# A change to a kernel

A Trainium2 kernel in Tile. Each change is traced through the code before it is run; then its result is given, and at the end why.

## The inputs

From the reference program:

~~~python
D_MODEL = 1024
BATCH = 1
SEQ = 1024
DEPTH = 1
HEAD_DIM = 64
N_HEADS_DIL = 8
N_HEADS_SB = 8
D_DIL = N_HEADS_DIL * HEAD_DIM
D_SB = N_HEADS_SB * HEAD_DIM
D_MIX = D_DIL + D_SB
DILATION_PATTERNS = ((128, 1), (512, 4), (2048, 16))
SB_BLOCK = 128
N_GROUPS = 4
EXPERTS_PER_GROUP = 8
N_EXPERTS = N_GROUPS * EXPERTS_PER_GROUP
TOP_K = 2
D_FF_EXPERT = D_MODEL // 2
MOE_BLOCK = 128
NORM_EPS = 1e-6
kernel_name = "hymba_dilated_stickbreak_hmoe_block"
_drawn_inputs = setup_inputs
def setup_inputs(seed: int = 0) -> dict:
    key = jax.random.key(seed)
    ks = jax.random.split(key, 16)
    d = D_MODEL
    def nrm(k, shape, std):
        return jax.random.normal(k, shape, jnp.float32) * std
    return {
        "x": nrm(ks[0], (BATCH, SEQ, d), 1.0),
        "c": nrm(ks[1], (BATCH, d), 1.0),
        "w_ada": nrm(ks[2], (DEPTH, d, 6 * d), 0.5 * d ** -0.5),
        "b_ada": nrm(ks[3], (DEPTH, 6 * d), 0.02),
        "g_mix": 1.0 + nrm(ks[4], (DEPTH, d), 0.02),
        "w_in": nrm(ks[5], (DEPTH, d, 3 * D_MIX), d ** -0.5),
        "g_dil_out": 1.0 + nrm(ks[6], (DEPTH, D_DIL), 0.02),
        "g_sb_out": 1.0 + nrm(ks[7], (DEPTH, D_SB), 0.02),
        "w_out": nrm(ks[8], (DEPTH, D_MIX, d), D_MIX ** -0.5),
        "g_ffn": 1.0 + nrm(ks[9], (DEPTH, d), 0.02),
        "w_group": nrm(ks[10], (DEPTH, d, N_GROUPS), d ** -0.5),
        "w_expert": nrm(ks[11], (DEPTH, d, N_EXPERTS), d ** -0.5),
        "w_gate": nrm(ks[12], (DEPTH, N_EXPERTS, d, D_FF_EXPERT), d ** -0.5),
        "w_up": nrm(ks[13], (DEPTH, N_EXPERTS, d, D_FF_EXPERT), d ** -0.5),
        "w_down": nrm(ks[14], (DEPTH, N_EXPERTS, D_FF_EXPERT, d), D_FF_EXPERT ** -0.5),
        "g_final": 1.0 + nrm(ks[15], (d,), 0.02),
    }
def setup_inputs(seed=0):
    import zlib
    import numpy as np
    out = dict(_drawn_inputs(seed))
    spreads = {}
    factors = {'g_mix': 6.093, 'g_dil_out': 8.0, 'g_sb_out': 8.0, 'g_ffn': 6.319, 'g_final': 2.863}
    for name, (base, spread) in spreads.items():
        noise = np.random.default_rng([zlib.crc32(name.encode()), seed]).standard_normal(out[name].shape)
        drawn = base * np.exp(spread * noise) if base else spread * noise
        out[name] = __import__('jax').numpy.asarray(drawn.astype(out[name].dtype))
    for name, factor in factors.items():
        out[name] = (out[name] * factor).astype(out[name].dtype)
    return out
~~~

## The kernel

This version passes the check below. Parts that the changes do not touch are left out, as marked.

~~~python
import numpy as np
import concourse.bass as bass
import concourse.bacc as bacc
import concourse.tile as tile
from concourse import mybir
from concourse.bass_utils import run_bass_kernel_spmd
F32 = mybir.dt.float32
F32R = mybir.dt.float32r
BF16 = mybir.dt.bfloat16
I32 = mybir.dt.int32
U32 = mybir.dt.uint32
AF = mybir.ActivationFunctionType
ALU = mybir.AluOpType
AX = mybir.AxisListType
PSUM = bass.MemoryType.PSUM
DRAM = bass.MemoryType.DRAM
T = 1024
D = 1024
KT = 8
NE = 32
CAP = 96
CAPS = 64
NF = 4
SMALL = tuple(range(NF + 1, NE, 2))
EPS = 1e-6
NSLOT = 49
BIG = 1.0e30
EMPTY = 4095.0
L7 = 3
WG = [1.3, 1.6, 1.3, 1.4, 1.0, 1.0, 1.2, 1.0]
DEF = 0
ORD = ['qabupt', 'qabupt', 'qabupt', 'qabupt', 'qabutp', 'qabutp', 'qabuputu', 'qabutp']
ADAS = [[0, 11, 2, 3], [1, 11, 4, 3], [2, 11, 2, 3]]
BI = 10
LAG = 2
OSP = 18
RP, RU = 6, 0
PO = 1
PO2 = 22
LDS = [6, 6, 11, 14, 18, 22, 28, 33, 33, 34]
PACE = 14
TZ, DZ = 2, 3
NG, NP = 12, 3
W2 = [0, 0]
W3 = [2, 3]
SK = 7
WT = 8
TM = "VVAAAAAA"
P2 = 2
LOADS0 = "10 w0 00 w1 11 01 w2 12 02 13 03 w3 14 04 15 05 16 06 17 07"
LO = 'GGGV'
M1 = "V"
VP = 5
VE = 'AVVAAVVV'
UT = 1
UF = [1, 1, 1, 1, 1, 1, 0.98, 0.91]
GE = 'GGGG'
QS = "AS"
TAIL = "s3 s4 s5 r0-3 o0 y o1 g3-6 o2 s6 s7 x o3 o4 g6-9 o5 o6 o7 o8"
XA, TA, DA = 6, 4, 5
LLX = 34
LT = 0
NT = 0
PLO = ()
class Units:
    def __init__(self, items=()):
        self.items = [i if isinstance(i, tuple) else (i, 1, None) for i in items]
        self.total = sum(i[1] for i in self.items)
        self.spent = 0
    def upto(self, frac):
        while self.items and self.spent + self.items[0][1] / 2 <= frac * self.total:
            fn, cost, ready = self.items[0]
            if ready is not None and not ready():
                return
            self.items.pop(0)
            self.spent += cost
            fn()
    def take(self, n):
        for _ in range(n):
            fn, cost, _ = self.items.pop(0)
            self.spent += cost
            fn()
    def rest(self):
        self.take(len(self.items))
def build(nc, tc, I, out, cap=CAP):
    from contextlib import ExitStack
    ctx = ExitStack()
    pool = lambda name, bufs, **kw: ctx.enter_context(tc.tile_pool(name=name, bufs=bufs, **kw))
    pool("pad", 1).tile([128, 32], F32, name="pad")
    up = pool("u", NSLOT)
    cp = pool("const", 1)
# ... lines 92 to 95 left out
    V, A, G, PE = nc.vector, nc.scalar, nc.gpsimd, nc.tensor
    E_ = dict(S=nc.sync, A=A, G=G, V=V)
    QA, QH = (E_[c] for c in QS)
    GATE = [0]
    def load(dst, src):
        d = nc.sync.dma_start(dst, src)
        if not GATE[0]:
            return
        queue_after(d, act_now())
    def act_now():
        return next(i for i in reversed(nc.cur_bb.bb.instructions) if i.engine == mybir.EngineType.Activation)
    def queue_after(d, ins):
        tc.add_manual_dep(d.ins, ins.name, mybir.DependencyInfo(
            mybir.DependencyClass.Sync, mybir.DependencyReason.DATA), reason="order of transfers")
    def slot(name, dt=F32):
        return up.tile([128, D], dt, name=name, tag="u")
    def bank(name, shape=(128, 512)):
        return pB.tile(list(shape), F32, name=name, tag="b")
    def wide(name):
        return pS.tile([128, 1024], F32, name=name, tag="S")
    def f32(ap):
        return ap.bitcast(F32)
    ident = cp.tile([128, 128], F32, name="ident")
    identb = cp.tile([128, 128], BF16, name="identb")
    negb = cp.tile([128, 128], BF16, name="negb")
    trib = cp.tile([128, 128], BF16, name="trib")
    onesb = cp.tile([128, 128], BF16, name="onesb")
    ones = cp.tile([128, 128], F32, name="ones")
    iot = cp.tile([128, max(NE, cap)], F32, name="iot")
    tid = cp.tile([128, KT], F32, name="tid")
    cols = cp.tile([128, 80], F32, name="cols")
    wr = cp.tile([128, KT, 36], F32, name="wr")
    zc = cp.tile([128, 36], F32, name="zc")
    eps = cp.tile([128, 1], F32, name="eps")
# ... lines 130 to 132 left out
    modc = cp.tile([128, 48], F32, name="modc")
    amix = cp.tile([128, KT], F32, name="amix")
    affn = cp.tile([128, KT], F32, name="affn")
# ... lines 136 to 138 left out
    def rsqrt(dst, ss, n, scale, eng=V):
        t = sp.tile([128, 4, n], F32, name="rs", tag="rs%d" % n)
        v, h, u, q = (t[:, i] for i in range(4))
        eng.tensor_scalar(v, ss, scale, EPS, op0=ALU.mult, op1=ALU.add)
        eng.tensor_scalar(q.bitcast(I32), v.bitcast(I32), -0.5, 1597463007.0, op0=ALU.mult, op1=ALU.add)
        eng.tensor_scalar(h, v, -0.5, None, op0=ALU.mult)
        for i in range(3):
            o = dst if i == 2 else q
            if n == 1:
                eng.tensor_scalar(u, q, q, h, op0=ALU.mult, op1=ALU.mult)
                eng.tensor_scalar(o, u, 1.5, q, op0=ALU.add, op1=ALU.mult)
            else:
                eng.tensor_mul(u, q, q)
                eng.tensor_mul(u, u, h)
                if eng is V:
                    eng.scalar_tensor_tensor(o, u, 1.5, q, op0=ALU.add, op1=ALU.mult)
                else:
                    eng.tensor_scalar(u, u, 1.5, None, op0=ALU.add)
                    eng.tensor_mul(o, u, q)
# ... lines 158 to 169 left out
    def ada(v, k):
        w = slot(f"wada{v}_{k}")
        r = v * 1024 + k * 128
        load(w, I["w_adaT"][r:r + 128, :])
        return w
    def ada_red(w, v, k):
        V.tensor_tensor_reduce(w, w, sc, op0=ALU.mult, op1=ALU.add, scale=1.0, scalar=0.0,
                               accum_out=modc[:, v * 8 + k:v * 8 + k + 1])
    def load_wqk(i):
        raw = slot(f"wqk{i}")
        load(raw, I["wqk"][i])
        return raw
    def load_wv(m, s):
        raw = slot(f"wv{m}_{s}")
        load(raw, I["wv"][m, :, s * 1024:(s + 1) * 1024])
        return raw
# ... lines 186 to 193 left out
    def gain(k):
        ada_red(wa[1, k], 1, k)
        V.tensor_add(mod3[:, 1, k:k + 1], mod3[:, 1, k:k + 1], bad3[:, 1, k:k + 1])
        V.scalar_tensor_tensor(amix[:, k:k + 1], modc[:, 8 + k:9 + k], 1.0, g_mix[:, k:k + 1],
                               op0=ALU.add, op1=ALU.mult)
    def shift(k):
        ada_red(wa[0, k], 0, k)
        V.tensor_add(mod3[:, 0, k:k + 1], mod3[:, 0, k:k + 1], bad3[:, 0, k:k + 1])
    def mod_k(k):
        ada_red(wa[1, k], 1, k)
        ada_red(wa[0, k], 0, k)
        V.tensor_add(mod3[:, 0:2, k], mod3[:, 0:2, k], bad3[:, 0:2, k])
        V.scalar_tensor_tensor(amix[:, k:k + 1], modc[:, 8 + k:9 + k], 1.0, g_mix[:, k:k + 1],
                               op0=ALU.add, op1=ALU.mult)
# ... lines 208 to 212 left out
    rx = cp.tile([128, KT], F32, name="rx")
    dgs = slot("dgs")
    Rps = {}
    def warm(n):
        if n:
            scr = bank("scr")
            for _ in range(n * 4):
                PE.matmul(scr[:, 0:128], onesb, onesb, start=True, stop=True)
    def add_sq(h, ks):
        c = halves[h]
        for k in ks:
            A.activation(sq[k][:, c], xT[k][:, c], AF.Square)
            if k:
                V.tensor_add(sq[0][:, c], sq[0][:, c], sq[k][:, c])
    def sums(h):
        ssx = bank(f"ssx{h}", (128, 4))
        for tt in range(4):
            j = 4 * h + tt
            PE.matmul(ssx[:, tt:tt + 1], sq[0][:, j * 128:(j + 1) * 128], ones[:, 0:1], start=True, stop=True)
        warm(W2[h])
        return ssx
    def over_rows(h, eng):
        Rps[h] = bank(f"Rps{h}")
        for tt in range(4 * h, 4 * h + 4):
            dg = dgs[:, tt * 128:(tt + 1) * 128]
            if eng is A or tt % 2:
                A.activation(dg, ident, AF.Copy, scale=rx[:, tt:tt + 1])
            else:
                V.tensor_scalar_mul(dg, ident, rx[:, tt:tt + 1])
            PE.matmul(Rps[h][:, (tt - 4 * h) * 128:(tt - 4 * h + 1) * 128], ones, dg, start=True, stop=True)
        warm(W3[h])
    add_sq(0, range(KT))
    ss0 = cp.tile([128, 4], F32, name="ss0")
    ps = sums(0)
# ... lines 247 to 254 left out
    def w0_split(i):
        hi, lo = slot(f"w0_{i}h", F32R), slot(f"w0_{i}l", F32R)
        A.activation(hi, wraw[i], AF.Copy)
        E_[LO[i]].tensor_sub(lo, wraw[i], f32(hi))
        wsp[i] = [w.rearrange("p (k c) -> p k c", k=KT if i < 2 else 4) for w in (hi, lo)]
# ... lines 260 to 267 left out
    acc = dp.tile([T, D], F32, name="acc")
    rows = dp.tile([1, 1024], F32, name="rows")
# ... lines 270 to 272 left out
        def fetch(v, k):
            st[v, k] = ada(v, k)
        def red(v, k):
            ada_red(st[v, k], v, k)
# ... lines 277 to 279 left out
        def fin():
            V.tensor_add(modc[:, 16:48], modc[:, 16:48], b_ada[:, 16:48])
            V.scalar_tensor_tensor(affn, modc[:, 32:40], 1.0, g_ffn, op0=ALU.add, op1=ALU.mult)
            nc.sync.dma_start(rows[0].rearrange("(k p) -> p k", p=128), modc[:, 16:24])
        def router():
            sh = slot("shb")
            V.tensor_copy(sh.rearrange("p (k t) -> p k t", k=KT),
                          modc[:, 24:32].unsqueeze(2).broadcast_to([128, KT, 128]))
            ps = bank("zc", (128, 36))
            for k in range(KT):
                PE.matmul(ps, sh[:, k * 128:(k + 1) * 128], wr[:, k, :], start=(k == 0), stop=(k == KT - 1))
            V.tensor_copy(zc, ps)
            V.tensor_mul(wr, wr, affn.unsqueeze(2).broadcast_to([128, KT, 36]))
# ... lines 293 to 295 left out
    def split(raw, name, hi=A, lo=V):
        h = slot(name + "h", F32R)
        l = slot(name + "l", F32R)
        (A.copy if hi is A else hi.tensor_copy)(h, raw)
        lo.tensor_sub(l, raw, f32(h))
        return h, l
    QK, evacs = {}, []
    def flush():
        for fn in evacs:
            fn()
        evacs.clear()
    def qk_alloc(p, which):
        if which == 0:
            QK[p] = dict(sa=slot(f"sa{p}", F32R), sb=slot(f"sb{p}", F32R))
        else:
            QK[p].update({n: slot(f"{n}{p}", F32R) for n in ("ka", "kb", "la", "lb")})
            G.memset(f32(QK[p]["la"][64:128]), 0.0)
            G.memset(f32(QK[p]["lb"][0:64]), 0.0)
# ... lines 314 to 329 left out
        def fetch(which):
            st["raw", which] = load_wqk(2 * p + which)
        def prep(which):
            hi, lo = split(st.pop(("raw", which)), f"w{which}{p}")
            st[which] = (hi.rearrange("p (k c) -> p k c", k=KT), lo.rearrange("p (k c) -> p k c", k=KT))
# ... lines 335 to 355 left out
    VV = {}
    def v_alloc(m):
        for p in (2 * m, 2 * m + 1):
            VV[p] = slot(f"v{p}").rearrange("p (t c) -> p t c", t=KT)
    def v_units(m):
        st = {}
        def fetch():
            for s in (0, 1):
                st["raw", s] = load_wv(m, s)
        def prep():
            for s in (0, 1):
                hi, lo = split(st.pop(("raw", s)), f"wv{m}_{s}", hi=V)
                st["h", s] = hi.rearrange("p (k c) -> p k c", k=4)
                st["l", s] = lo.rearrange("p (k c) -> p k c", k=4)
# ... lines 370 to 385 left out
    oT_dram = dp.tile([4, 128, 4, 256], F32, name="oT_dram")
# ... lines 387 to 389 left out
    S, P, PT = {}, {}, {}
    def info(s):
        p, i = divmod(s, 16)
        if p == KT - 1:
            return p, 2 * (3 - i // 4) + i % 4 // 2, i % 2, False
        return p, i // 2, i % 2, p < 4
    def load_bias(p):
        for hd in (0, 1):
            Bt[p, hd] = slot(f"B{p}_{hd}")
            load(Bt[p, hd], I["bias"][2 * p + hd])
    def qk(s_):
        p, qb, hd, dil = info(s_)
        t = QK[p]
        L = T - 128 * qb
# ... lines 404 to 416 left out
    def soft_a(s_):
        p, qb, hd, dil = info(s_)
        L = T - 128 * qb
# ... lines 420 to 422 left out
        if dil:
            e = e[:, :L]
            st = sp.tile([128, 4], F32, name=f"st{s_}", tag="st", bufs=4)
# ... lines 426 to 434 left out
    def soft_b(s_):
        p, qb, hd, dil = info(s_)
        L = T - 128 * qb
        b, k = P[s_]
        if dil:
            V.reciprocal(k[:, 3:4], k[:, 2:3])
            V.tensor_scalar_mul(b[:, :L], b[:, :L], k[:, 3:4])
        else:
            V.tensor_tensor_scan(k[:, :L], k[:, :L], k[:, :L], 1.0, op0=ALU.mult, op1=ALU.bypass)
            V.tensor_mul(b[:, 1:L], b[:, 1:L], k[:, 0:L - 1])
# ... lines 445 to 466 left out
        ps = bank(f"o{p}_{g}", (128, 256))
# ... lines 468 to 490 left out
    def squares(p, g, src):
        grp = p // 4
        if p % 4 == 0 and grp not in osum:
            osum[grp] = slot(f"osum{grp}").rearrange("p (g q) -> p g q", g=4)
        if p % 4 == 0:
            G.tensor_mul(osum[grp][:, g], src, src)
        else:
            sq = sp.tile([128, 256], F32, name=f"osq{p}_{g}", tag="osq", bufs=1)
            G.tensor_mul(sq, src, src)
            G.tensor_add(osum[grp][:, g], osum[grp][:, g], sq)
    for grp in (0, 1):
        r_out[grp] = cp.tile([128, KT], F32, name=f"r_out{grp}")
    def norm_tiles(grp, t0, t1):
        ss = bank(f"sso{grp}_{t0}", (128, KT))
        for tt in range(t0, t1):
            PE.matmul(ss[:, tt:tt + 1], osum[grp][:, tt // 2, tt % 2 * 128:tt % 2 * 128 + 128], ones[:, 0:1],
                      start=True, stop=True)
        rsqrt(r_out[grp][:, t0:t1], ss[:, t0:t1], t1 - t0, 1.0 / 512)
    bc = {}
    WO, OS, X1 = {}, {}, {}
    def load_bc(i, name):
        bc[name] = slot("bc_" + name)
        load(bc[name], rows[i:i + 1, :].broadcast_to([128, 1024]))
    def spread_row(name, col, eng):
        t = bc[name] = slot("bc_" + name)
        for h in (0, 1):
            ps = bank(f"bc_{name}{h}")
            for k in range(4 * h, 4 * h + 4):
                c = slice(k * 128, k * 128 + 128)
                if eng is A:
                    A.activation(t[:, c], ident, AF.Copy, scale=col[:, k:k + 1])
                else:
                    eng.tensor_scalar(t[:, c], ident, col[:, k:k + 1], None, op0=ALU.mult)
                PE.matmul(ps[:, c.start - h * 512:c.stop - h * 512], ones, t[:, c], start=True, stop=True)
            A.activation(t[:, h * 512:h * 512 + 512], ps, AF.Copy)
    def load_wo(k):
        WO[k] = slot(f"wo{k}")
        load(WO[k], I["w_out"][k * 128:(k + 1) * 128, :])
    def gate_wo(k, eng):
        eng.tensor_mul(WO[k], WO[k], bc["gate"])
    def split_wo(k):
        raw = WO[k]
        hi, lo = WO[k] = (slot(f"wo{k}h", F32R), slot(f"wo{k}l", F32R))
        A.activation(hi, raw, AF.Copy, scale=g_out[:, k:k + 1])
        return lambda: V.scalar_tensor_tensor(lo, raw, g_out[:, k:k + 1], f32(hi), op0=ALU.mult, op1=ALU.subtract)
    OS = {}
    def load_o(g):
        OT["d", g] = slot(f"oTr{g}").rearrange("p (i q) -> p i q", i=4)
        load(OT["d", g], oT_dram[g])
    def split_o(grp, g, raw, part=slice(0, 4)):
        if (grp, g) not in OS:
            OS[grp, g] = tuple(slot(f"o{grp}{g}{n}", F32R).rearrange("p (i q) -> p i q", i=4) for n in "hl")
        hi, lo = OS[grp, g]
        A.activation(hi[:, part], raw[:, part], AF.Copy)
        return lambda: V.tensor_sub(lo[:, part], raw[:, part], f32(hi[:, part]))
    def load_x1(tt, src):
        X1[tt] = slot(f"x1_{tt}")
        load(X1[tt], src[tt * 128:tt * 128 + 128, :])
# ... lines 549 to 564 left out
    def x1_store(tt):
        nc.sync.dma_start(acc[tt * 128:tt * 128 + 128, :], X1.pop(tt))
    TL = [6, 7, 4, 5, 2, 3, 0, 1]
    def out_units():
# ... lines 569 to 571 left out
        def start():
            GATE[0] = 1
            load_bc(0, "gate")
            load_wo(0)
            load_wo(1)
            load_o(3)
        def start2():
            load_wo(2)
            load_wo(3)
            load_o(2)
            for tt in TL[:2]:
                load_x1(tt, I["x"])
        def wsplit(k):
            low["w", k] = split_wo(k)
        def osplit(g):
            low["o", g] = split_o(0, g, OT.pop(("d", g)))
        put(start)
        put(start2)
# ... lines 590 to 592 left out
        put(lambda: (wsplit(0), gate_wo(2, E_[GE[2]])), 1)
        put(lambda: (low.pop(("o", 3))(), low.pop(("w", 0))(), wsplit(1), gate_wo(3, E_[GE[3]])), 1)
        put(lambda: (low.pop(("w", 1))(), wsplit(2)), 1)
        put(lambda: (low.pop(("w", 2))(), wsplit(3)), 1)
        put(lambda: low.pop(("w", 3))())
        for n, tt in enumerate(TL):
            k, g = 4 + n // 2, tt // 2
# ... lines 600 to 611 left out
            if n % 2 == 0:
                if g > 0:
                    put(lambda g=g: low.pop(("o", g - 1))())
                if k > 4:
                    put(lambda k=k: low.pop(("w", k - 1))())
            else:
                put(lambda k=k: wsplit(k))
            put(lambda t=tt: x1_store(t))
        put(lambda: low.pop(("w", 7))())
        return us
    x1d = dp.tile([T, D], F32, name="x1d")
    csum = cp.tile([128, NE], BF16, name="csum")
    extA = cp.tile([128, KT, 5], F32, name="extA")
    rkA = cp.tile([128, KT, 2], F32, name="rkA")
    ptab = cp.tile([128, 65], F32, name="ptab")
    permi = cp.tile([1, NE], I32, name="permi")
    lsP = cp.tile([cap, NE], I32, name="lsP")
    capx = cp.tile([32, 128], F32, name="capx")
    lacc = cp.tile([cap, 3 * NE], F32, name="lacc")
    ls = cp.tile([cap, NE], I32, name="ls")
    wlP = cp.tile([cap, 2 * NE], F32, name="wlP")
    r2A = cp.tile([128, KT], F32, name="r2A")
    zzs = [cp.tile([128, 40], F32, name=f"zz_{i}") for i in (0, 1)]
    G.memset(csum, 0.0)
    G.memset(lacc[:, 0:NE], EMPTY)
    G.memset(lacc[:, NE:3 * NE], 0.0)
    for t8 in zzs:
        G.memset(t8, -BIG)
    R = {}
    def small(tt, shape, name, dt=F32, **kw):
        return sp.tile([128] + list(shape), dt, name=f"{name}{tt}", tag=name, **kw)
    def section(tt):
        i = TL.index(tt) % 3
        if ("room", i // 2) not in R:
            R["room", i // 2] = slot(f"room{i // 2}")
        return R["room", i // 2][:, i % 2 * 512:i % 2 * 512 + 512]
    def route0(tt):
        x1 = X1[tt]
        x1T = R[tt]
        X1.pop(tt)
        for x in (0, 1):
            tp = bank(f"x1p{tt}_{x}")
            for i in range(4):
                k = 4 * x + i
                PE.transpose(tp[:, i * 128:(i + 1) * 128], x1[:, k * 128:(k + 1) * 128], ident)
            A.activation(x1T[:, x * 512:(x + 1) * 512], tp, AF.Copy)
    def logits(tt):
        x1T = R[tt]
        lt = bank(f"lt{tt}", (36, 128))
        for k in range(KT):
            PE.matmul(lt, wr[:, k, :], x1T[:, k * 128:(k + 1) * 128], start=(k == 0), stop=(k == KT - 1))
        lts = x1T[:36, 0:128]
        A.activation(lts, lt, AF.Copy)
        R[tt] = lts
    def route1(tt):
        z = lambda *a, **k: small(tt, *a, **k)
        lp = bank(f"lg{tt}", (128, 36))
        PE.transpose(lp, R[tt], ident[:36, :36])
        zz = zzs[tt % 2]
        V.scalar_tensor_tensor(zz[:, 0:36], lp, r2A[:, tt:tt + 1], zc, op0=ALU.mult, op1=ALU.add)
        yield
        mg, ig, igf = z([8], "mg"), z([8], "ig", U32), z([1], "igf")
        V.max(out=mg, in_=zz[:, 32:40])
# ... lines 675 to 687 left out
        V.max(out=me, in_=lge)
# ... lines 689 to 695 left out
        o1, o2, cc = at[:, 192:192 + NE], at[:, 224:224 + NE], z([NE], "cc", BF16)
# ... lines 697 to 703 left out
    def exps(tt):
        r = R[tt]
        r["sg"], r["e2"] = small(tt, [1], "sg"), small(tt, [1], "e2")
        A.activation(r["dg"], r["dg"], AF.Exp, accum_out=r["sg"])
        A.activation(r["e2"], r["me"][:, 0:1], AF.Exp, bias=r["me"][:, 1:2], scale=-1.0)
    def route2(tt, before=()):
        r = R[tt]
        o1, o2, cc = r["o1"], r["o2"], r["cc"]
        rp = bank(f"rk{tt}", (128, NE))
        PE.matmul(rp, trib, cc, start=True, stop=False)
        for t in before:
            PE.matmul(rp, onesb, R[t]["cc"], start=False, stop=False)
        PE.matmul(rp, onesb, csum, start=False, stop=True)
# ... lines 717 to 721 left out
        yield
        for c, o in enumerate((o1, o2)):
            V.tensor_tensor_reduce(j1, o, rp, op0=ALU.mult, op1=ALU.add, scale=1.0, scalar=0.0,
                                   accum_out=rk[:, c:c + 1])
        yield
        for c in (0, 1):
            V.tensor_scalar(at[c], iot[:, 0:cap], rk[:, c:c + 1], None, op0=ALU.is_equal)
        yield
        for c in (0, 1):
            o = (o1, o2)[c]
            A.activation(ow[c][:, 0:NE], o, AF.Copy, scale=tid[:, tt:tt + 1])
            A.activation(ow[c][:, 2 * NE:3 * NE], o, AF.Copy, scale=r2A[:, tt:tt + 1])
        r["at"] = at
    def count(tt):
        V.tensor_add(csum, csum, R[tt]["cc"])
    def lists(*tts):
        lp = bank(f"ls{tts[0]}", (cap, 3 * NE))
        ms = [(R[tt]["at"][c], R[tt]["ow"][c]) for tt in tts for c in (0, 1)]
        for n, (a, o) in enumerate(ms):
            PE.matmul(lp, a, o, start=(n == 0), stop=(n == len(ms) - 1))
        if TL[-1] in tts:
            V.tensor_add(ls, lacc[:, 0:NE], lp[:, 0:NE])
        V.tensor_add(lacc, lacc, lp)
    def route3(tt):
        r = R[tt]
        sg, e2, ext = r["sg"], r["e2"], r["ext"]
        den = small(tt, [1], "den")
        V.scalar_tensor_tensor(den, e2, 1.0, sg, op0=ALU.add, op1=ALU.mult)
        yield
        V.reciprocal(ext[:, 0:1], den)
        yield
        V.tensor_mul(ext[:, 1:2], ext[:, 0:1], e2)
        yield
        for c in (0, 1):
            A.activation(r["ow"][c][:, NE:2 * NE], r[("o1", "o2")[c]], AF.Copy, scale=ext[:, c:c + 1])
    def run(*gens):
        from itertools import zip_longest
        for _ in zip_longest(*gens):
            pass
    def places():
        pl = slot("pl")
        t = pl[:32]
        key, lsT, pm, eb = t[:, 0:32], t[:, 32:32 + 3 * cap], t[:, 320:352], t[:, 352:480]
        kc, rank, cp_ = t[:, 480:481], t[:, 481:482], t[:, 482:483]
        c1, c2, c3 = bank("pl1", (128, 64)), bank("pl2", (128, 512)), bank("pl3", (128, 128))
        PE.matmul(c1[:32, 0:32], onesb[:, 0:32], csum, start=True, stop=True)
        PE.matmul(c1[:32, 32:33], csum, onesb[:, 0:1], start=True, stop=True)
        for i in range(3):
            PE.transpose(c2[:32, i * cap:i * cap + cap], lacc[:, i * NE:i * NE + NE], ident[:cap, :cap])
        V.scalar_tensor_tensor(key, c1[:32, 0:32], 32.0, ptab[:32, 32:64], op0=ALU.mult, op1=ALU.add)
        V.scalar_tensor_tensor(kc, c1[:32, 32:33], 32.0, ptab[:32, 64:65], op0=ALU.mult, op1=ALU.add)
        A.activation(lsT, c2[:32, 0:3 * cap], AF.Copy)
        V.tensor_scalar(key, key, kc, None, op0=ALU.is_lt)
        V.reduce_sum(rank, key, axis=AX.X)
        V.tensor_scalar(pm, ptab[:32, 0:32], rank, None, op0=ALU.is_equal)
        V.tensor_scalar(eb, ones[:32], tid[:32, 0:1], EMPTY, op0=ALU.mult, op1=ALU.add)
        PE.matmul(c3[:, 0:32], eb, pm, start=True, stop=True)
        for i in range(3):
            PE.matmul(c3[:cap, 32 + 32 * i:64 + 32 * i], lsT[:, i * cap:i * cap + cap], pm, start=True, stop=True)
        V.tensor_copy(permi, c3[0:1, 0:32])
        V.tensor_copy(lsP, c3[:cap, 32:64])
        V.tensor_copy(wlP, c3[:cap, 64:128])
        V.tensor_scalar(cp_, rank, float(len(SMALL)), float(cap - CAPS), op0=ALU.is_ge, op1=ALU.mult)
        V.tensor_scalar(capx, ones[:32], cp_, float(CAPS), op0=ALU.mult, op1=ALU.add)
    SS2 = {}
    def norm2(tt):
        c = slice(tt * 128, tt * 128 + 128)
        x1 = X1[tt]
        R[tt] = slot(f"x1T_{tt}")
        ss2 = SS2[tt] = sp.tile([128, 2], F32, name=f"ss2_{tt}", tag="ss2")
        QH.dma_start(x1d[c, :], x1)
        for h in (0, 1):
            n = slice(h * 512, h * 512 + 512)
            A.activation(R[tt][:, n], x1[:, n], AF.Square, accum_out=ss2[:, h:h + 1])
        QA.dma_start(acc[c, :], x1)
    def norm2r(tt):
        ss2 = SS2.pop(tt)
        G.tensor_add(ss2[:, 0:1], ss2[:, 0:1], ss2[:, 1:2])
        rsqrt(r2A[:, tt:tt + 1], ss2[:, 0:1], 1, 1.0 / D, G)
    EW, XE, ST, EREG = {}, {}, {}, {}
    capof = lambda e: CAPS if e in SMALL else cap
    listof = lambda e: (ls if e < NF else lsP)[:capof(e), e:e + 1]
    fetched = []
    order = [("G", 0, k) for k in range(KT)]
    order.insert(XA, ("X", 1, 0))
    for e in range(NE):
# ... lines 808 to 811 left out
        order += nxt[:ta] + [("T", e, 0)] + nxt[ta:da] + [("D", e, f) for f in range(4)] + [("Y", e, 0)] + nxt[da:]
    wseq = [o for o in order if o[0] in "GD"]
    wpos = {o: n for n, o in enumerate(wseq)}
    loaded, after = [0], [None]
    def load_to(n):
        while loaded[0] < min(n, len(wseq)):
            kind, e, i = wseq[loaded[0]]
            c = i if kind == "G" else KT + i
            w = slot(f"ew{e}_{c}")
            cc = slice(c * 1024, (c + 1) * 1024)
            if e < NF:
                src = I["we"][e, :, cc]
            else:
                if i == 0 and kind == "G":
                    EREG[e] = nc.sync.value_load(permi[0:1, e:e + 1], min_val=0, max_val=NE - 1)
                src = I["we"][bass.ds(EREG[e], 1), :, cc].rearrange("o p c -> (o p) c")
            d = nc.sync.dma_start(w, src)
            if after[0] is None:
                queue_after(d, act_now())
                if len(fetched) >= PACE:
                    queue_after(d, fetched[-PACE])
                fetched.append(d.ins)
            else:
                queue_after(d, after[0])
                if loaded[0] >= len(wseq) - NG:
                    queue_after(d, fetched[-NP])
                fetched.append(d.ins)
            EW[kind, e, i] = w
            loaded[0] += 1
    def alloc_x():
        for e in range(3):
            XE[e] = slot(f"xe{e}")
            G.memset(XE[e][:cap], 0.0)
    def end_units():
        p0 = lambda f: (f, 0, None)
        us = [p0(lambda: (load_x1(TL[0], acc), load_x1(TL[1], acc)))]
        def spread(us, mark, to):
            m = len(us) - mark
            for j in range(m, 0, -1):
                us.insert(mark + j, p0(lambda c=held[0] + (to - held[0]) * j // m: load_to(c)))
            held[0] = to
        held = [0]
        for n in range(KT + 1):
            mark = len(us)
            def put(f, d, cost=0):
                if 0 <= n - d < KT:
                    us.append((lambda t=TL[n - d]: f(t), cost, None))
# ... lines 859 to 861 left out
            if 1 < n + 1 < KT:
                us.append(p0(lambda t=TL[n + 1]: load_x1(t, acc)))
            if n < KT:
                put(lambda t: run(route3(t)), 3)
# ... lines 866 to 873 left out
            else:
                t, u, w = TL[-1], TL[-2], TL[-3]
                us += [p0(f) for f in (
                    lambda: norm2r(t), lambda: route0(t), lambda: run(route1(u), route3(w)), lambda: exps(u),
                    lambda: logits(t), lambda: (run(route2(u)), count(u)), lambda: run(route3(u)),
                    lambda: run(route1(t)), lambda: exps(t), lambda: lists(w, u),
                    lambda: run(route2(t)), lambda: run(route3(t)), lambda: lists(t), lambda: count(t))]
                us.insert(mark, p0(alloc_x))
            spread(us, mark, LOADS[n])
        us.append(p0(lambda: load_to(LOADS[KT + 1])))
        return us
    LOADS = LDS
# ... lines 886 to 892 left out
    for n, (p, fetch, prep, ms) in enumerate(seq):
        items = list(ms)
        h = len(items) // 2
        if n + 1 < len(seq):
            items.insert(h, seq[n + 1][2])
        if n + 2 < len(seq):
            items.insert(1, seq[n + 2][1])
        work[p] += items
    def v_first(k, tt):
        wh, wl = (w[:, k % 4] for w in wsp[2 + k // 4])
        c = slice(tt * 128, tt * 128 + 128)
        ps = pb[tt // 2][:, (tt % 2) * 256:(tt % 2) * 256 + 256]
        PE.matmul(ps, hh[k][:, c], wh, start=(k == 0 and tt % 2 == 0), stop=False)
        PE.matmul(ps, hh[k][:, c], wl, start=False, stop=False)
        PE.matmul(ps, hl[k][:, c], wh, start=False, stop=(k == KT - 1 and tt % 2 == 1))
# ... lines 908 to 955 left out
        for tt in range(VP):
            v_first(k, tt)
    for tt in range(VP, KT):
# ... lines 959 to 968 left out
    OSPLIT = OSP
# ... lines 970 to 980 left out
    G.iota(iot, pattern=[[1, max(NE, cap)]], base=0, channel_multiplier=0, allow_small_or_imprecise_dtypes=True)
    G.iota(tid, pattern=[[128, KT]], base=-int(EMPTY), channel_multiplier=1, allow_small_or_imprecise_dtypes=True)
    v_alloc(0)
    def v_evac(i):
        for p in (0, 1):
            (A.copy if VE[2 * i + p] == "A" else V.tensor_copy)(
                VV[p][:, 2 * i:2 * i + 2], pb[i].rearrange("p (t c) -> p t c", t=2)[:, :, p * 128:p * 128 + 128])
# ... lines 988 to 997 left out
    NS = 128
    pend, last, fresh, late = list(range(NS)), [], set(), []
# ... lines 1000 to 1044 left out
        last = todo
# ... lines 1046 to 1049 left out
    def load_x(e):
        g = G.indirect_dma_start(out=XE[e % 3][:capof(e)], out_offset=None, in_=x1d[:],
                                 in_offset=bass.IndirectOffsetOnAxis(ap=listof(e), axis=0),
                                 bounds_check=T - 1, oob_is_err=False)
        if e == 1:
            after[0] = g.ins
    def scale_x(e):
        xe, c = XE[e % 3], capof(e)
        r2 = (lacc[:, 2 * NE:] if e < NF else wlP[:, NE:])[:c, e:e + 1]
        if e:
            A.activation(xe[:c], xe[:c], AF.Copy, scale=r2)
        else:
            A.activation(xe[:c, 0:384], xe[:c, 0:384], AF.Copy, scale=r2)
            V.tensor_scalar(xe[:c, 384:1024], xe[:c, 384:1024], r2, None, op0=ALU.mult)
    def affine(k, dst, src):
        if k % 2:
            V.tensor_scalar(dst, src, affn[:, k:k + 1], modc[:, 24 + k:25 + k], op0=ALU.mult, op1=ALU.add)
        else:
            A.activation(dst, src, AF.Identity, scale=affn[:, k:k + 1], bias=modc[:, 24 + k:25 + k])
    def xpose(e):
        xe, c = XE[e % 3], capof(e)
        wl = lacc[:, NE:3 * NE] if e < NF else wlP
        st = ST[e] = dict(wt=wl[:c, e:e + 1],
                          x=slot(f"xs{e}")[:, :KT * c].rearrange("p (k t) -> p k t", k=KT))
        n = 512 // c // 4 * 4
        for k0 in range(0, KT, n):
            tp = bank(f"xp{e}_{k0}", (128, n, c))
            for k in range(k0, k0 + n):
                PE.transpose(tp[:, k - k0, :], xe[:c, k * 128:(k + 1) * 128], ident[:c, :c])
            for k in range(k0, k0 + n):
                affine(k, st["x"][:, k], tp[:, k - k0, :])
    def products(ps, a, e, kind, i, n):
        w = EW[kind, e, i]
        for h in (0, 1):
            PE.matmul(ps[h * 64:h * 64 + 64, 0:512], a[:, i, 0:64], w[:, h * 512:h * 512 + 512],
                      start=(i == 0), stop=(i == n - 1))
        if i % 4 == 3:
            for j in range(i - 3, i + 1):
                w = EW.pop((kind, e, j))
                for h in (0, 1) if e not in SMALL else ():
                    r = 64 * (j % 2) + 32 * h
                    PE.matmul(ps[r:r + 32, 512:1024], a[:, j, 64:96], w[:, h * 512:h * 512 + 512],
                              start=(j < 2), stop=(j >= n - 2))
    def others(t, ps):
        A.activation(t, ps[64:128, 512:1024], AF.Copy)
        V.tensor_add(t, t, ps[0:64, 512:1024])
    def gate_up(e, k):
        st, c = ST[e], capof(e)
        if k == 0:
            st["gu"] = wide(f"gu{e}")
        ps = st["gu"]
        products(ps, st["x"], e, "G", k, KT)
# ... lines 1102 to 1114 left out
    def act_t(e):
        st, c = ST[e], capof(e)
        act = st.pop("act")
        tp = bank(f"ap{e}", (128, 4, c))
        for f in range(4):
            PE.transpose(tp[:, f, :], act[:c, f * 128:(f + 1) * 128], ident[:c, :c])
        st["a"] = slot(f"at{e}")[:, 0:4 * c].rearrange("p (k t) -> p k t", k=4)
        A.activation(st["a"], tp, AF.Copy)
    def down(e, f):
        st = ST[e]
        if f == 0:
            st["y"] = wide(f"y{e}")
        products(st["y"], st["a"], e, "D", f, 4)
    def finish(e):
        st, c = ST.pop(e), capof(e)
        ps = st["y"]
        ys = slot(f"ys{e}")
        g = bc["gate2"]
        halves = [(slice(h * 512, h * 512 + 512), h) for h in (0, 1)]
        for n, h in halves:
            r = slice(h * 64, h * 64 + 64)
            V.tensor_mul(ys[0:64, n], ps[r, 0:512], g[r, n])
        if c > 64:
            t = slot(f"yt{e}")[0:64, 0:512]
            others(t, ps)
            for n, h in halves:
                r = slice(h * 32, h * 32 + 32)
                V.tensor_mul(ys[64:96, n], t[r], g[r, n])
        if e == NE - 1:
            ST["last"] = ys
        else:
            add_rows(e, ys)
        if e == NE - 2:
            f_load()
    def add_rows(e, ys):
        G.indirect_dma_start(out=acc[:], out_offset=bass.IndirectOffsetOnAxis(ap=listof(e), axis=0),
                             in_=ys[:capof(e)], in_offset=None, bounds_check=T - 1, oob_is_err=False,
                             compute_op=ALU.add)
    ssf = cp.tile([128, KT + 1], F32, name="ssf")
    rf = cp.tile([128, KT + 1], F32, name="rf")
    G.memset(ssf, 1.0)
    FX, FY = [], {}
    def f_load():
        load_to(len(wseq))
        for tt in range(KT):
            x = slot(f"fx{tt}")
            nc.sync.dma_start(x, acc[tt * 128:tt * 128 + 128, :])
            FX.append(x)
        G.indirect_dma_start(out=XL[:CAPS], out_offset=None, in_=acc[:],
                             in_offset=bass.IndirectOffsetOnAxis(ap=listof(NE - 1), axis=0),
                             bounds_check=T - 1, oob_is_err=False)
    def f_square(tt, x, n=128):
        FY[tt] = slot(f"fy{tt}")
        A.activation(FY[tt][:n], x[:n], AF.Square, accum_out=ssf[:n, tt:tt + 1])
    def f_out(tt):
        y = FY.pop(tt)
        if tt < KT:
            V.scalar_tensor_tensor(y, FX[tt], rf[:, tt:tt + 1], bc["final"], op0=ALU.mult, op1=ALU.mult)
            nc.sync.dma_start(out[tt * 128:tt * 128 + 128, :], y)
        else:
            V.scalar_tensor_tensor(y[:CAPS], XL[:CAPS], rf[:CAPS, tt:tt + 1], bc["final"][:CAPS],
                                   op0=ALU.mult, op1=ALU.mult)
            G.indirect_dma_start(out=out[:], out_offset=bass.IndirectOffsetOnAxis(ap=listof(NE - 1), axis=0),
                                 in_=y[:CAPS], in_offset=None, bounds_check=T - 1, oob_is_err=False)
    LL = LLX
    load_x(0)
    load_x(1)
    load_x(2)
    places()
    spread_row("gate2", modc[:, 40:48], A)
    warm(WT)
    scale_x(0)
    xpose(0)
    scale_x(1)
    for o in order:
        kind, e, i = o
        if kind in "GD":
            load_to(max(loaded[0], wpos[o] + LL - wpos[o] * LT // len(wseq)))
        if kind == "G":
            gate_up(e, i)
        elif kind == "X":
            xpose(e)
            if e + 1 < NE:
                scale_x(e + 1)
            if e + 2 < NE:
                load_x(e + 2)
        elif kind == "T":
            act_t(e)
        elif kind == "D":
            down(e, i)
        elif kind == "Y" and e < NE - 1:
            finish(e)
        if o == ("G", NE - 2, 4):
            spread_row("final", cols[:, 72:80], G)
            XL = slot("xlast")
            G.memset(XL[:CAPS], 0.0)
        if e == NE - 1 and kind == "D" and i:
            f_square(i - 1, FX[i - 1])
    def xl_add():
        V.tensor_add(XL[:CAPS], XL[:CAPS], ST["last"][:CAPS])
        f_square(KT, XL, CAPS)
    sq_ = lambda tt: f_square(tt, FX[tt])
    rs_ = lambda a, b, eng=V: rsqrt(rf[:, a:b], ssf[:, a:b], b - a, 1.0 / D, eng)
    for st in TAIL.split():
        k, a = st[0], [int(x) for x in st[1:].split("-") if x]
        if k == "y":
            finish(NE - 1)
        elif k == "s":
            sq_(a[0])
        elif k == "x":
            xl_add()
        elif k == "o":
            f_out(a[0])
        elif k in "rg":
            rs_(*a, eng=V if k == "r" else G)
    cnt = bank("cnt", (128, 2, NE))
    PE.matmul(cnt[:, 0], onesb, csum, start=True, stop=True)
    PE.matmul(cnt[:, 1], capx, ident[:32, :32], start=True, stop=True)
    cape = cp.tile([128, NE], F32, name="cape")
    cmax = cp.tile([128, 1], F32, name="cmax")
    cmi = cp.tile([128, 1], I32, name="cmi")
    V.tensor_copy(cape, cnt[:, 1])
    over = sp.tile([128, NE], F32, name="over", tag="over", bufs=1)
    V.tensor_sub(over, cnt[:, 0], cape)
    V.reduce_max(cmax, over, axis=AX.X)
    V.tensor_scalar(cmi, cmax, 0.0, None, op0=ALU.max)
    wovd = dp.tile([128, NE, KT], F32, name="wovd")
    rv = nc.values_load(cmi[0:1, 0:1], min_val=0, max_val=T)
    with tc.If(rv > 0):
        add_rows(NE - 1, ST.pop("last"))
        wov = slot("wov")[:, 0:NE * KT].rearrange("p (e t) -> p e t", e=NE)
        wk = slot("wk")
        for tt in range(KT):
            for c in (0, 1):
                o, j, ov = wk[:, 0:32], wk[:, 32:64], wk[:, 64:65]
                V.tensor_scalar(o, iot[:, 0:NE], extA[:, tt, 3 + c:4 + c], None, op0=ALU.is_equal)
                V.tensor_tensor_reduce(j, o, cape, op0=ALU.mult, op1=ALU.add, scale=1.0, scalar=0.0, accum_out=ov)
                V.tensor_scalar(ov, ov, rkA[:, tt, c:c + 1], extA[:, tt, c:c + 1], op0=ALU.is_le, op1=ALU.mult)
                if c:
                    V.scalar_tensor_tensor(wov[:, :, tt], o, ov, wov[:, :, tt], op0=ALU.mult, op1=ALU.add)
                else:
                    V.tensor_scalar(wov[:, :, tt], o, ov, None, op0=ALU.mult)
        nc.sync.dma_start(wovd, wov)
        with tc.For_i(0, NE, 1) as e:
            ow = [slot(f"ow{c}") for c in range(12)]
            for c in range(12):
                nc.sync.dma_start(ow[c], I["we"][bass.ds(e, 1), :, c * 1024:(c + 1) * 1024].rearrange("o p c -> (o p) c"))
            wc = sp.tile([128, KT], F32, name="wc")
            nc.sync.dma_start(wc, wovd[:, bass.ds(e, 1), :].rearrange("p o t -> p (o t)"))
            work2 = [[slot(f"o{n}{i}") for n in ("x", "xt", "act", "ys", "ac")] for i in (0, 1)]
            for tt in range(KT):
                c = slice(tt * 128, tt * 128 + 128)
# ... lines 1267 to 1269 left out
                for s in (0, 1):
                    tp = bank(f"oxp{tt}_{s}")
                    for k in range(4 * s, 4 * s + 4):
                        PE.transpose(tp[:, k % 4 * 128:k % 4 * 128 + 128], x[:, k * 128:(k + 1) * 128], ident)
                    for k in range(4 * s, 4 * s + 4):
                        affine(k, xt[:, k * 128:(k + 1) * 128], tp[:, k % 4 * 128:k % 4 * 128 + 128])
                ps = wide(f"ogu{tt}")
                for k in range(KT):
                    for o in (0, 512):
# ... lines 1279 to 1281 left out
                V.tensor_mul(act[:, 0:512], act[:, 0:512], ps[:, 512:1024])
                tp = bank(f"oap{tt}")
                for f in range(4):
                    PE.transpose(tp[:, f * 128:(f + 1) * 128], act[:, f * 128:(f + 1) * 128], ident)
                V.tensor_copy(act[:, 512:1024], tp)
                py = wide(f"oy{tt}")
                for f in range(4):
                    for o in (0, 512):
                        PE.matmul(py[:, o:o + 512], act[:, 512 + f * 128:512 + (f + 1) * 128],
                                  ow[8 + f][:, o:o + 512], start=(f == 0), stop=(f == 3))
                V.scalar_tensor_tensor(y, py, wc[:, tt:tt + 1], bc["gate2"], op0=ALU.mult, op1=ALU.mult)
                nc.sync.dma_start(a, acc[c, :])
                V.tensor_add(a, a, y)
                nc.sync.dma_start(acc[c, :], a)
        fx = []
        for tt in range(KT):
            x = slot(f"ofx{tt}")
            nc.sync.dma_start(x, acc[tt * 128:tt * 128 + 128, :])
            fx.append(x)
        for tt in range(KT):
            x = fx[tt]
            y = slot(f"ofy{tt}")
            ss = sp.tile([128, 2], F32, name=f"ssf_{tt}", tag="ssf")
            A.activation(y, x, AF.Square, accum_out=ss[:, 0:1])
            rsqrt(ss[:, 1:2], ss[:, 0:1], 1, 1.0 / D)
            V.scalar_tensor_tensor(y, x, ss[:, 1:2], bc["final"], op0=ALU.mult, op1=ALU.mult)
# ... lines 1308 to 1311 left out
    mult = ((d >= 0) & (d <= 128)).astype(np.int64)
# ... lines 1313 to 1331 left out
        ident=np.eye(128, dtype=np.float32),
# ... lines 1333 to 1364 left out
def kernel(**inputs):
    arrays = layout(**inputs)
    nc = bacc.Bacc("TRN2", target_bir_lowering=False, num_devices=1)
    I = {k: nc.dram_tensor(k, v.shape, mybir.dt.from_np(v.dtype), kind="ExternalInput").ap()
         for k, v in arrays.items()}
    out = nc.dram_tensor("out", (T, D), F32, kind="ExternalOutput").ap()
    with tile.TileContext(nc) as tc:
        with tc.manual_schedule():
            build(nc, tc, I, out)
    r = run_bass_kernel_spmd(nc, [arrays], core_ids=[0])
    o = np.asarray(r.results[0]["out"])
    return np.ascontiguousarray(o[::-1]).reshape(1, T, D)
~~~

## The check

Each version is built for the chip and then run in the instruction-level simulator with its race detector on. The run must end, and the outputs must be finite and agree with the reference within bounds. A version can fail by a data race, a semaphore race, a deadlock, NaN or inf, wrong values, a read of memory that it has not written, or a refusal by the build. The simulator fills memory that was never written with NaN and refuses most reads of bytes that still belong to an earlier tile. Tile gives a tile its slot at its first write; tiles of one tag take their slots in the order in which the code first writes them, while other ready work may be reordered; a deadlock over slots is found when the kernel is built.

## Change 1, to the kernel above

~~~diff
--- before.py
+++ after.py
@@ -21,7 +21,7 @@
 CAP = 96
 CAPS = 64
 NF = 4
-SMALL = tuple(range(NF + 1, NE, 2))
+SMALL = tuple(range(NF + 1, NE - 3, 2)) + (NE - 2, NE - 1)
 EPS = 1e-6
 NSLOT = 49
 BIG = 1.0e30
@@ -40,7 +40,6 @@
 LDS = [6, 6, 11, 14, 18, 22, 28, 33, 33, 34]
 PACE = 14
 TZ, DZ = 2, 3
-NG, NP = 12, 3
 W2 = [0, 0]
 W3 = [2, 3]
 SK = 7
@@ -56,7 +55,7 @@
 UF = [1, 1, 1, 1, 1, 1, 0.98, 0.91]
 GE = 'GGGG'
 QS = "AS"
-TAIL = "s3 s4 s5 r0-3 o0 y o1 g3-6 o2 s6 s7 x o3 o4 g6-9 o5 o6 o7 o8"
+TAIL = "y s3 r0-4 o0 s4 s5 x o1 o2 s6 s7 o3 r4-9 o4 o5 o6 o7 o8"
 XA, TA, DA = 6, 4, 5
 LLX = 34
 LT = 0
@@ -626,6 +625,8 @@
     ptab = cp.tile([128, 65], F32, name="ptab")
     permi = cp.tile([1, NE], I32, name="permi")
     lsP = cp.tile([cap, NE], I32, name="lsP")
+    lsL = cp.tile([128, 1], I32, name="lsL")
+    lsLf = cp.tile([128, 1], F32, name="lsLf")
     capx = cp.tile([32, 128], F32, name="capx")
     lacc = cp.tile([cap, 3 * NE], F32, name="lacc")
     ls = cp.tile([cap, NE], I32, name="ls")
@@ -778,9 +779,14 @@
         PE.matmul(c3[:, 0:32], eb, pm, start=True, stop=True)
         for i in range(3):
             PE.matmul(c3[:cap, 32 + 32 * i:64 + 32 * i], lsT[:, i * cap:i * cap + cap], pm, start=True, stop=True)
+        for i in (0, 1):
+            PE.matmul(c1[i * 64:i * 64 + 64, 40:41], lsT[:, 0:64], pm[:, NE - 2 + i:NE - 1 + i],
+                      start=True, stop=True)
         V.tensor_copy(permi, c3[0:1, 0:32])
         V.tensor_copy(lsP, c3[:cap, 32:64])
         V.tensor_copy(wlP, c3[:cap, 64:128])
+        V.tensor_copy(lsL, c1[:, 40:41])
+        V.tensor_copy(lsLf, c1[:, 40:41])
         V.tensor_scalar(cp_, rank, float(len(SMALL)), float(cap - CAPS), op0=ALU.is_ge, op1=ALU.mult)
         V.tensor_scalar(capx, ones[:32], cp_, float(CAPS), op0=ALU.mult, op1=ALU.add)
     SS2 = {}
@@ -833,8 +839,6 @@
                 fetched.append(d.ins)
             else:
                 queue_after(d, after[0])
-                if loaded[0] >= len(wseq) - NG:
-                    queue_after(d, fetched[-NP])
                 fetched.append(d.ins)
             EW[kind, e, i] = w
             loaded[0] += 1
@@ -1128,23 +1132,22 @@
     def finish(e):
         st, c = ST.pop(e), capof(e)
         ps = st["y"]
-        ys = slot(f"ys{e}")
+        p0 = 64 if e == NE - 1 else 0
+        ys = YL if e >= NE - 2 else slot(f"ys{e}")
         g = bc["gate2"]
         halves = [(slice(h * 512, h * 512 + 512), h) for h in (0, 1)]
         for n, h in halves:
             r = slice(h * 64, h * 64 + 64)
-            V.tensor_mul(ys[0:64, n], ps[r, 0:512], g[r, n])
+            V.tensor_mul(ys[p0:p0 + 64, n], ps[r, 0:512], g[r, n])
         if c > 64:
             t = slot(f"yt{e}")[0:64, 0:512]
             others(t, ps)
             for n, h in halves:
                 r = slice(h * 32, h * 32 + 32)
                 V.tensor_mul(ys[64:96, n], t[r], g[r, n])
-        if e == NE - 1:
-            ST["last"] = ys
-        else:
+        if e < NE - 2:
             add_rows(e, ys)
-        if e == NE - 2:
+        if e == NE - 3:
             f_load()
     def add_rows(e, ys):
         G.indirect_dma_start(out=acc[:], out_offset=bass.IndirectOffsetOnAxis(ap=listof(e), axis=0),
@@ -1152,6 +1155,7 @@
                              compute_op=ALU.add)
     ssf = cp.tile([128, KT + 1], F32, name="ssf")
     rf = cp.tile([128, KT + 1], F32, name="rf")
+    rows_l = bass.IndirectOffsetOnAxis(ap=lsL[:, 0:1], axis=0)
     G.memset(ssf, 1.0)
     FX, FY = [], {}
     def f_load():
@@ -1160,22 +1164,20 @@
             x = slot(f"fx{tt}")
             nc.sync.dma_start(x, acc[tt * 128:tt * 128 + 128, :])
             FX.append(x)
-        G.indirect_dma_start(out=XL[:CAPS], out_offset=None, in_=acc[:],
-                             in_offset=bass.IndirectOffsetOnAxis(ap=listof(NE - 1), axis=0),
+        G.indirect_dma_start(out=XL, out_offset=None, in_=acc[:], in_offset=rows_l,
                              bounds_check=T - 1, oob_is_err=False)
-    def f_square(tt, x, n=128):
+    def f_square(tt, x):
         FY[tt] = slot(f"fy{tt}")
-        A.activation(FY[tt][:n], x[:n], AF.Square, accum_out=ssf[:n, tt:tt + 1])
+        A.activation(FY[tt], x, AF.Square, accum_out=ssf[:, tt:tt + 1])
     def f_out(tt):
         y = FY.pop(tt)
+        V.scalar_tensor_tensor(y, FX[tt] if tt < KT else XL, rf[:, tt:tt + 1], bc["final"],
+                               op0=ALU.mult, op1=ALU.mult)
         if tt < KT:
-            V.scalar_tensor_tensor(y, FX[tt], rf[:, tt:tt + 1], bc["final"], op0=ALU.mult, op1=ALU.mult)
             nc.sync.dma_start(out[tt * 128:tt * 128 + 128, :], y)
         else:
-            V.scalar_tensor_tensor(y[:CAPS], XL[:CAPS], rf[:CAPS, tt:tt + 1], bc["final"][:CAPS],
-                                   op0=ALU.mult, op1=ALU.mult)
-            G.indirect_dma_start(out=out[:], out_offset=bass.IndirectOffsetOnAxis(ap=listof(NE - 1), axis=0),
-                                 in_=y[:CAPS], in_offset=None, bounds_check=T - 1, oob_is_err=False)
+            G.indirect_dma_start(out=out[:], out_offset=rows_l, in_=y, in_offset=None,
+                                 bounds_check=T - 1, oob_is_err=False)
     LL = LLX
     load_x(0)
     load_x(1)
@@ -1204,15 +1206,23 @@
             down(e, i)
         elif kind == "Y" and e < NE - 1:
             finish(e)
-        if o == ("G", NE - 2, 4):
+        if o == ("G", NE - 3, 4):
             spread_row("final", cols[:, 72:80], G)
-            XL = slot("xlast")
-            G.memset(XL[:CAPS], 0.0)
+            XL, YL = slot("xlast"), slot("ylast")
+            ML = slot("same")[:, 0:128]
+            G.memset(XL, 0.0)
+            A.activation(ML, ident, AF.Copy, scale=lsLf)
+            mp = bank("same", (128, 128))
+            PE.matmul(mp, ones, ML, start=True, stop=True)
+            V.tensor_scalar(ML, mp, lsLf, None, op0=ALU.is_equal)
         if e == NE - 1 and kind == "D" and i:
             f_square(i - 1, FX[i - 1])
     def xl_add():
-        V.tensor_add(XL[:CAPS], XL[:CAPS], ST["last"][:CAPS])
-        f_square(KT, XL, CAPS)
+        xp = wide("xla")
+        for h in (0, 1):
+            PE.matmul(xp[:, h * 512:h * 512 + 512], ML, YL[:, h * 512:h * 512 + 512], start=True, stop=True)
+        V.tensor_add(XL, XL, xp)
+        f_square(KT, XL)
     sq_ = lambda tt: f_square(tt, FX[tt])
     rs_ = lambda a, b, eng=V: rsqrt(rf[:, a:b], ssf[:, a:b], b - a, 1.0 / D, eng)
     for st in TAIL.split():
@@ -1241,7 +1251,8 @@
     wovd = dp.tile([128, NE, KT], F32, name="wovd")
     rv = nc.values_load(cmi[0:1, 0:1], min_val=0, max_val=T)
     with tc.If(rv > 0):
-        add_rows(NE - 1, ST.pop("last"))
+        add_rows(NE - 2, YL)
+        add_rows(NE - 1, YL[64:128])
         wov = slot("wov")[:, 0:NE * KT].rearrange("p (e t) -> p e t", e=NE)
         wk = slot("wk")
         for tt in range(KT):
~~~

### Trace

1. The hunks, in order.
- `SMALL` becomes 5,7,…,27 plus 30 and 31.
- `NG, NP` go.
- `TAIL` is reordered; the `rsqrt` widths become 4 and 5.
- `lsL` [128,1] I32 and `lsLf` [128,1] F32 join the const pool.
- `places` adds two matmuls into column 40 of `c1` and two copies out of it.
- `load_to` loses one queue dependency near the end.
- `finish` writes experts 30 and 31 into `YL`; `f_load` moves to expert 29.
- `rows_l` indexes 128 rows; `XL` gather, squares and scatter use 128 partitions.
- The trigger moves to ("G", 29, 4) and adds `YL`, `ML`, a PSUM bank `same`.
- `xl_add` multiplies `ML` by `YL` through a wide PSUM tile.
- The `If` adds two row sets.

2. Does the number of small places change? `range(5, 32, 2)` has 14 members. `range(5, 29, 2)` is 5..27, 12 members, plus 2 gives 14. `cp_` compares rank with `len(SMALL)` = 14, unchanged. `ptab` is filled in lines that are left out, so whether it follows `SMALL` cannot be read. It is not guessed at.

3. Who reads sizes of expert 29 and 30? 29 is now 96 rows, 30 is 64. `products` skips columns 512:1024 for 30, and `finish` skips `others` because c = 64. `xpose` gives n = 512//64//4*4 = 8 for 30, and 512//96//4*4 = 4 for 29. Each tile is at most 512 fp32, one bank. All sizes go through `capof`.

4. The new matmuls: `lsT[:, 0:64]` is K=32, M=64, and `pm[:, 30:31]`, `pm[:, 31:32]` are N=1. `lsT` fills columns 32..319 of the slot and `pm` 320..351, so there is no overlap. The outputs are `c1[0:64, 40:41]` and `c1[64:128, 40:41]`: start partitions 0 and 64, legal column tiles. Could `start=True` spoil columns 0:33? The Trainium skill's PSUM page states that only written bits are cleared, not data; moreover `key` and `kc` have already read those columns, since `pm` derives from `rank`, which derives from `key`. No accumulation is open there.

5. Is all of `c1[:, 40:41]` written before `V.tensor_copy(lsL, c1[:, 40:41])`? Partitions 0:64 and 64:128 are both covered. The values are token numbers 0..1023 or 4095, selected by a one-hot column, so fp32 carries them exactly and the I32 copy matches what `lsP` receives.

6. `ML`: `A.activation(ML, ident, AF.Copy, scale=lsLf)` gives diag(l). `ones` times that puts l[j] in column j of every row of `mp`. `is_equal` with the per-partition l[i] gives ML[i,j] = (l[i] == l[j]). The V write of `ML` follows the matmul that reads it because it reads `mp`. Ident, ones and lsLf are all written earlier. The matrix is symmetric, so using it as the stationary operand gives the intended sum.

7. Is the arithmetic right when a token uses both experts? Say rows 3 and 70 hold token 500. `XL` rows 3 and 70 both gather acc[500], without experts 30 and 31. `xp` rows 3 and 70 are both YL[3] + YL[70]. Both rows end as the same complete sum. A token in only one list gets its single row. So no contribution is lost or doubled.

8. The scatter then names row 500 twice in one DMA. The Trainium skill's DMA page says a repeated row of a plain scatter keeps one writer's data. Columns 3 and 70 of `ML` are identical, so both rows carry the same sum, and either writer is correct. Whether a detector objects within one DMA is not settled by a printed line; no two instructions are involved.

9. Empty entries: index 4095 exceeds `bounds_check=T - 1`, with `oob_is_err=False`. `G.memset(XL, 0.0)` now covers all 128 rows, so the ungathered rows are 0. The `XE` rows were cleared in `alloc_x` and later hold finite scaled rows, so `YL` for empty slots is finite. Their squares and `rf` are finite and they are not scattered.

10. Is every row of `YL` written before `xl_add`? `finish(30)` writes [0:64] in both halves with p0 = 0. `finish(31)` sets p0 = 64 and writes [64:128]. In `TAIL`, "y" precedes "x". Each multiply has one PSUM input `ps[r]` and one SBUF input `g[r]`, starting at 0 or 64, legal. `YL` is 4 KiB per partition, columns 0..1023 all written.

11. Order of `f_load`: ("G", 29, 4) precedes every D and Y of expert 29, because gate products feed the down products. So `XL` exists when `finish(29)` calls `f_load`. That call comes after `add_rows(29, ys)`, since 29 < 30. The reads of `acc` conflict with the accumulates on a pool tile, which Tile orders. Experts 30 and 31 no longer touch `acc` in the main path, so `fx` may load early.

12. Slots: after D of 29, the pending weights are at most 8 + 4 + 8 + 4 = 24. Adding 8 `fx`, `XL`, `YL`, `ML`, two `bc` rows and 3 `XE` gives 40. Working tiles (xs30, act, at, ys29, yt29, xs31) bring about 46 of 49. This is an upper figure, since the gate weights of 30 popped before Y leave it. Later, weights retire four at a time while `FY` adds one at a time. `YL` is first written after the `fx` loads and waits for no later tile. No cycle appears, though lines 808 to 811 and parts of `gate_up` are left out.

13. The removed `queue_after(d, fetched[-NP])` held the last 12 weight loads behind earlier ones. Slot release and data dependencies remain, so only pacing goes. Earlier loads cannot wait on later ones.

14. `TAIL`, by index: D of 31 squares 0, 1, 2. Then y, s3, `r0-4` reads ssf 0..3, all written. o0, s4, s5, x (index 8), o1, o2, s6, s7, o3, `r4-9` reads 4..8, all written. o4..o8 follow. Widths 4 and 5 use tags `rs4`, `rs5`; the growth is tens of bytes, and the pool total cannot be formed.

15. `xl_add`: two N=512 matmuls into separate banks of a wide tile, both `start=True`, then `V.tensor_add(XL, XL, xp)` with one PSUM input. `finish(31)` has finished with its own wide tile by then, or Tile makes the new one wait.

16. `out`: `f_out(8)` scatters over rows that `f_out(0..7)` stored. It is the last call in `TAIL`, and both name `out`, so the write-after-write is visible by tensor. The scatter's gather/scatter index tile `lsL` is written once, in `places`.

17. The `If`: `add_rows(30, YL)` takes `YL[:64]`, and `add_rows(31, YL[64:128])` takes the other half. They are two DMAs on one tensor `acc`, so duplicates across them are ordered accumulates. `ST["last"]` has no remaining reader.

18. Weighing: the riskiest new access is the 128-row scatter with possible repeated rows, closed by `V.tensor_scalar(ML, mp, lsLf, None, op0=ALU.is_equal)`, which makes repeats equal. Residual doubts are the unseen `ptab`, pool space, and slots. The forecast is that the version should pass.

Verdict before the run: it passes the check (chance of passing: 80 in 100).

### Result

The version passed the check. It also gave the right result on a Trainium2 chip.

## Why change 1 passed

A near version read memory that it had not written, or went out of bounds:

~~~text
RuntimeError: Attempt to read data for sbuf tensor rf_6911 (id: 883) accessed memory that's uninitialized
~~~

From that version to this one:

~~~diff
--- before.py
+++ after.py
@@ -56,5 +56,5 @@
 GE = 'GGGG'
 QS = "AS"
-TAIL = "y s3 r0-3 o0 x s4 o1 s5 s6 o2 s7 o3 r4-9 o4 o5 o6 o7 o8"
+TAIL = "y s3 r0-4 o0 s4 s5 x o1 o2 s6 s7 o3 r4-9 o4 o5 o6 o7 o8"
 XA, TA, DA = 6, 4, 5
 LLX = 34
~~~

The place most easily broken was the coverage of `rf` in `TAIL`. `rs_` computes `rf[:, a:b]`, end excluded, and `f_out(tt)` reads `rf[:, tt:tt + 1]`. Here `r0-4` writes columns 0 to 3 and `r4-9` writes 4 to 8, so all nine columns that `o0` to `o8` read are written first. The squares are ready too: the D loop of expert 31 squares 0, 1 and 2, `s3` precedes `r0-4`, and s4 to s7 and x precede `r4-9`.

The near version had `r0-3` and `r4-9`. Those write columns 0 to 2 and 4 to 8, so column 3 is never written. `o3` then reads `rf[:, 3:4]`. The message names tensor `rf` as uninitialized, and `TAIL` is the only line that differs, so `o3` is the read.

The kernel before the change was protected by three adjoining ranges, `r0-3`, `g3-6` and `g6-9`. The deciding rule, that a read of unwritten memory such as this one is refused, comes from the message; the missing column comes from the code.

The merged list of experts 30 and 31 also holds: `ML` gives two rows of one token equal sums, so the DMA page's one-writer outcome for a repeated row is harmless.

The trace in hindsight. Step 14 decided it: "`r0-4` reads ssf 0..3" and "`r4-9` reads 4..8" leave no gap, which is exactly where the near version failed.

Step 3 has one false statement: "All sizes go through `capof`". `products` uses fixed `0:64` and `64:96` with `e not in SMALL`, and `finish` fixes `64:96`; these agree with `capof` at 64 and 96, so nothing breaks.

Step 2 left open whether `ptab`, which is left out, follows `SMALL`, and step 12's 46 of 49 slots is partly a guess, with lines left out. The pass settles the doubts on space and slots for this version, and shows no fault from `ptab`. Whether any token stood in both last lists is not shown.

To carry over. When a step string regroups column ranges with an excluded end, check that the ranges adjoin and cover every column that a later step reads, and that each range's inputs are computed before it.
